# A change to a kernel

A Trainium2 kernel in raw Bass. Each change is traced through the code before it is run; then its result is given, and at the end why.

## The inputs

From the reference program:

~~~python
D_MODEL = 1024
BATCH = 1
SEQ = 256
DEPTH = 2
GRID_W = 64
CTX_LEN = 256
HEAD_DIM = 64
A_HEADS = 8
A_KV_HEADS = 2
A_GROUP = A_HEADS // A_KV_HEADS
B_HEADS = 4
C_GROUPS = 4
C_GROUP_DIM = 64
C_WIDTH = C_GROUPS * C_GROUP_DIM
POOL_WINDOWS = (2, 4, 8, 16)
NA_WIN_ROWS = 8
NA_WIN_COLS = 16
Q_BLOCK = 128
ROPE_THETA = 10000.0
AXIS_ROPE_DIM = HEAD_DIM // 2
N_BRANCHES = 3
D_FF = 2816
N_EXPERTS = 8
TOP_K = 2
D_FF_EXPERT = 3584
N_DENSE_LAYERS = (DEPTH + 1) // 2
N_MOE_LAYERS = DEPTH // 2
EPS = 1e-6
A_Q = A_HEADS * HEAD_DIM
A_KV = A_KV_HEADS * HEAD_DIM
B_W = B_HEADS * HEAD_DIM
IN_SPLITS = (A_Q, A_KV, A_KV, B_W, B_W, B_W, C_WIDTH, N_BRANCHES * D_MODEL)
IN_COLS = sum(IN_SPLITS)
kernel_name = "hybrid_parallel_gqa_natten_pool_moe_diffusion"
_drawn_inputs = setup_inputs
def setup_inputs(seed: int = 0) -> dict:
    key = jax.random.key(seed)
    ks = jax.random.split(key, 32)
    f32 = jnp.float32
    D = D_MODEL
    def nrm(k, shape, scale):
        return jax.random.normal(k, shape, f32) * scale
    return {
        "x": nrm(ks[0], (BATCH, SEQ, D), 1.0),
        "c": nrm(ks[1], (BATCH, D), 1.0),
        "ctx": nrm(ks[2], (BATCH, CTX_LEN, D), 1.0),
        "c_ctx": nrm(ks[3], (D,), 1.0),
        "w_mod": nrm(ks[4], (DEPTH, D, 6 * D), 0.5 * D ** -0.5),
        "b_mod": nrm(ks[5], (DEPTH, 6 * D), 0.02),
        "norm1_g": 1.0 + nrm(ks[6], (DEPTH, D), 0.02),
        "norm2_g": 1.0 + nrm(ks[7], (DEPTH, D), 0.02),
        "w_in": nrm(ks[8], (DEPTH, D, IN_COLS), D ** -0.5),
        "q_norm_g": 1.0 + nrm(ks[9], (DEPTH, HEAD_DIM), 0.02),
        "k_norm_g": 1.0 + nrm(ks[10], (DEPTH, HEAD_DIM), 0.02),
        "na_rel_bias": nrm(ks[11], (DEPTH, B_HEADS, 2 * NA_WIN_ROWS - 1, 2 * NA_WIN_COLS - 1), 0.5),
        "pool_w": nrm(ks[12], (DEPTH, C_GROUPS, C_GROUP_DIM, C_GROUP_DIM), C_GROUP_DIM ** -0.5),
        "pool_scale": 1.0 + nrm(ks[13], (DEPTH, C_WIDTH), 0.1),
        "w_branch_a": nrm(ks[14], (DEPTH, A_Q, D), A_Q ** -0.5),
        "w_branch_b": nrm(ks[15], (DEPTH, B_W, D), B_W ** -0.5),
        "w_branch_c": nrm(ks[16], (DEPTH, C_WIDTH, D), C_WIDTH ** -0.5),
        "w_out": nrm(ks[17], (DEPTH, D, D), D ** -0.5),
        "ffn_w1": nrm(ks[18], (N_DENSE_LAYERS, D, D_FF), D ** -0.5),
        "ffn_w3": nrm(ks[19], (N_DENSE_LAYERS, D, D_FF), D ** -0.5),
        "ffn_w2": nrm(ks[20], (N_DENSE_LAYERS, D_FF, D), D_FF ** -0.5),
        "router_w": nrm(ks[21], (N_MOE_LAYERS, D, N_EXPERTS), D ** -0.5),
        "router_b": nrm(ks[22], (N_MOE_LAYERS, N_EXPERTS), 0.01),
        "moe_w1": nrm(ks[23], (N_MOE_LAYERS, N_EXPERTS, D, D_FF_EXPERT), D ** -0.5),
        "moe_w3": nrm(ks[24], (N_MOE_LAYERS, N_EXPERTS, D, D_FF_EXPERT), D ** -0.5),
        "moe_w2": nrm(ks[25], (N_MOE_LAYERS, N_EXPERTS, D_FF_EXPERT, D), D_FF_EXPERT ** -0.5),
        "final_g": 1.0 + nrm(ks[26], (D,), 0.02),
    }
def setup_inputs(seed=0):
    import zlib
    import numpy as np
    out = dict(_drawn_inputs(seed))
    spreads = {}
    factors = {'norm1_g': 7.039,
     'norm2_g': 3.814,
     'q_norm_g': 8.0,
     'k_norm_g': 8.0,
     'na_rel_bias': 5.724,
     'router_b': 4.63,
     'final_g': 2.79}
    for name, (base, spread) in spreads.items():
        noise = np.random.default_rng([zlib.crc32(name.encode()), seed]).standard_normal(out[name].shape)
        drawn = base * np.exp(spread * noise) if base else spread * noise
        out[name] = __import__('jax').numpy.asarray(drawn.astype(out[name].dtype))
    for name, factor in factors.items():
        out[name] = (out[name] * factor).astype(out[name].dtype)
    return out
~~~

## The kernel

This version passes the check below. Parts that the changes do not touch are left out, as marked.

~~~python
from contextlib import ExitStack
import numpy as np
import concourse.bass as bass
from concourse import mybir
F32 = mybir.dt.float32
F32R = mybir.dt.float32r
I32 = mybir.dt.int32
ALU = mybir.AluOpType
ACT = mybir.ActivationFunctionType
AX = mybir.AxisListType.X
P = 128
D = 1024
DC = D // P
S = 256
T = 2 * S
CTX, LAT = 0, 1
DEPTH = 2
HD = 64
GRID_W = 64
KEY_TILES = T // P
F_DENSE = 2816
FC = F_DENSE // P
PART_CHUNKS = (8, 8, 6)
N_EXPERTS = 8
F_EXPERT = 3584
# ... lines 26 to 31 stand in the diff
MOE_RING = 7
MOE_SPLIT = 4
LO_DVE = 3
BANKS = 5
MASKED = -1e30
CONST_COLS = {}
_at = 0
for _name, _n in (("ident", P), ("ones", P), ("perm", P), ("before", P), ("blk2", 2), ("cos", S), ("sin", S),
                  ("wmask", GRID_W), ("iota", PASSES * SLOTS), ("lower", 64), ("eps", 1), ("fold", 4)):
    CONST_COLS[_name] = (_at, _at + _n)
    _at += _n
N_CONST = _at
VEC_COLS = {}
_at = 0
for _name, _n in (("bmod", 48), ("g1", DC), ("g2", DC), ("gq", 1), ("gk", 1), ("pscale", 2)):
    for _l in range(DEPTH):
        VEC_COLS[_name, _l] = (_at, _at + _n)
        _at += _n
for _name, _n in (("final", DC), ("cond", 2 * DC), ("rw", DC * N_EXPERTS), ("rb", N_EXPERTS)):
    VEC_COLS[_name] = (_at, _at + _n)
    _at += _n
# ... lines 53 to 60 left out
def attention_steps(layer):
    return [(p, t) for p, (_, _, stream) in enumerate(attention_pairs(layer))
# ... lines 63 to 74 left out
def schedule():
# ... lines 76 to 93 left out
    for layer in range(DEPTH):
# ... lines 95 to 129 left out
        if layer == 0:
            for part, n in enumerate(PART_CHUNKS):
# ... lines 132 to 135 left out
                for j in range(4):
                    slabs.append(("w2", part, j))
                    fills.extend(("down", part, j, m) for m in range(2))
# ... lines 139 to 141 left out
    return {k: n for n, k in enumerate(slabs)}, {k: n for n, k in enumerate(fills)}
SLABS, FILLS = schedule()
SPLITS = {k: n for n, k in enumerate(k for k in SLABS if is_split(k))}
SHARED = [("in", 0, 0), ("in", 0, 1)] + [("in", 1, s) for s in range(1, 19)]
SHARED.sort(key=SPLITS.get)
def last_fill(slab):
# ... lines 148 to 162 left out
    return ("down", slab[1], slab[2], 1)
EXPERT_SLABS = []
for _g in range(GROUPS):
    EXPERT_SLABS += [("up", _g, 0), ("up", _g, 1)]
    if _g:
        EXPERT_SLABS.append(("down", _g - 1))
EXPERT_SLABS.append(("down", GROUPS - 1))
EXPERT_AT = {k: n for n, k in enumerate(EXPERT_SLABS)}
# ... lines 171 to 175 left out
for _n in range(STEPS):
    STREAM += [("up", _n, 0), ("up", _n, 1)]
    if _n:
        STREAM.append(("down", _n - 1))
STREAM.append(("down", STEPS - 1))
STREAM_AT = {k: n for n, k in enumerate(STREAM)}
assert len(STREAM) == N_EXPERTS * N_EXPERT_SLABS
SCATTER_AT, TURN_AT, ONEHOT_AT, GATHER_AT = 2, 7, 8, 12
def build(nc, a):
    with ExitStack() as ctx:
        base = -(-nc.sbuf_base // 32) * 32
        def at(name, kb, shape, dt=F32):
            return nc.alloc_sbuf_tensor_at(name, shape, dt, offset=base + -(-int(kb * 1024) // 32) * 32)
        def sem(name):
            return ctx.enter_context(nc.semaphore(name))
# ... lines 191 to 195 left out
        start_slab = [at(f"start_slab{i}", kb, [P, DC, 256]) for i, kb in
                      enumerate((56, 64, 72, 80, 88, 100, 148, 156))]
# ... lines 198 to 216 left out
        PR = at("PR", 164, [P, 2, 2, T])
        PT = at("PT", 172, [P, 4, 4, S])
        QK_SQ = at("QK_SQ", 164, [P, 5, T])
        SQ_SUM = at("SQ_SUM", 176, [P, T])
        SQ = at("SQ", 180, [P, 2, T])
        TMP = at("TMP", 184, [P, 2, T])
        DT = at("DT", 164, [P, 2, T])
        H_NEW = at("H_NEW", 168, [P, 4, T])
        PW = at("PW", 188, [P, 2, P])
        CONST = at("CONST", 189, [P, N_CONST])
        VEC = at("VEC", 195, [P, N_VEC])
        kb = 195 + N_VEC * 4 / 1024
        small = {}
        for name, n in (("cond", 32 * DC), ("modrow", 1024), ("mod0", 96), ("mod1", 96), ("scale1", 2 * DC), ("scale2", 2 * DC),
                        ("rms", 4), ("rrms", 4), ("qks", 40), ("qkr", 40), ("gq8", 1),
                        ("sqrt", 1), ("mx", 48), ("nm", 48), ("rs", 48), ("ri", 48), ("t1", S)):
            kb = -(-kb * 1024 // 32) * 32 / 1024
            small[name] = at(f"s_{name}", kb, [P, n])
            kb += n * 4 / 1024
        assert kb <= 207, kb
        moe_slab = [at(f"moe_slab{i}", 8 * ((i + RING) % MOE_RING), [P, 4, 512]) for i in range(MOE_RING)]
# ... lines 238 to 249 stand in the diff
        SCATTER = at("SCATTER", 179, [SLOTS, S])
        R1 = at("R1", 148, [P, 2, 8])
        CMP = at("CMP", 148.25, [P, 2, 8, 8])
        CMP2 = at("CMP2", 149, [P, 2, 8, 8])
        RANK, SEL, EX, POS1 = (at(n, 149.5 + i / 8, [P, 2, 8]) for i, n in enumerate(
            ("RANK", "SEL", "EX", "POS1")))
        W, POS = (at(n, 150 + i / 8, [P, 2, N_EXPERTS + 1]) for i, n in enumerate(("W", "POS")))
        RM, RSUM, RINV = (at(n, 150.5 + i / 8, [P, 2]) for i, n in enumerate(("RM", "RSUM", "RINV")))
        COUNT = at("COUNT", 151, [P, 8], I32)
        COUNTF = at("COUNTF", 151.125, [P, 8])
        MAXF = at("MAXF", 151.25, [P, 1])
        MAXI = at("MAXI", 151.375, [P, 1], I32)
        OUT = at("OUT", 132, [P, DC, S])
        SQF = at("SQF", 0, [P, DC, S])
        RMSF, RINVF = at("RMSF", 8, [P, S]), at("RINVF", 9, [P, S])
        def const(name, p0=0, p1=P):
            lo, hi = CONST_COLS[name]
            return CONST[p0:p1, lo:hi]
        def vec(name):
            lo, hi = VEC_COLS[name]
            return VEC[:, lo:hi]
        ident, ones, eps = const("ident"), const("ones"), const("eps")
        MOD = [small["mod0"], small["mod1"]]
        def mod_vec(layer, part, chunk, stream):
            col = (part * DC + chunk) * 2 + (1 - stream)
            return MOD[layer][:, col:col + 1]
        bank = [psum(f"bank{i}", [P, 512]) for i in range(BANKS)]
        turned = [psum(f"turned{i}", [P, 512]) for i in range(2)]
        pv_bank = psum("pv_bank", [P, 512])
        consts_in, vecs_in, x_in, pool_in = sem("consts_in"), sem("vecs_in"), sem("x_in"), sem("pool_in")
        slab_in = [sem(f"slab_in{i}") for i in range(RING)]
        start_in = [sem(f"start_in{i}") for i in MOD_AT_START]
        side_in = [sem(f"side_in{i}") for i in range(2)]
        bcast_ready = {k: sem(f"bcast_ready{i}") for i, k in enumerate(((0, 1), (0, 2), (1, 1), (1, 2)))}
        hi_ready, lo_pool, lo_dve = sem("hi_ready"), sem("lo_pool"), sem("lo_dve")
        h_hi_ready, h_lo_ready = ({k: sem(f"{n}{k[0]}{k[1]}") for k in ((0, 1), (0, 2), (1, 1))}
                                  for n in ("h_hi_ready", "h_lo_ready"))
        hid_hi_ready, hid_lo_ready = sem("hid_hi_ready"), sem("hid_lo_ready")
# ... lines 288 to 292 left out
        norms = [(0, 1), (0, 2), (1, 1), (1, 2)]
        sq_ready = {k: sem(f"sq_ready{i}") for i, k in enumerate(norms)}
        sq_summed = {k: sem(f"sq_summed{i}") for i, k in enumerate(norms)}
        stat_ready, final_rms, final_rrms = sem("stat_ready"), sem("final_rms"), sem("final_rrms")
        rrms_ready = {k: sem(f"rrms_ready{i}") for i, k in enumerate(norms)}
        tmp_ready = {k: sem(f"tmp_ready{i}") for i, k in enumerate(norms)}
        h_ready = {k: sem(f"h_ready{i}") for i, k in enumerate(norms)}
        scale_ready = sem("scale_ready")
        qk_sq = [sem(f"qk_sq{l}") for l in L]
        qk_rrms = [sem(f"qk_rrms{l}") for l in L]
        qk_ready = [sem(f"qk_ready{l}") for l in L]
        bias_in, bias_ready = [sem(f"bias_in{l}") for l in L], [sem(f"bias_ready{l}") for l in L]
        pw_in = [sem(f"pw_in{l}") for l in L]
        nm_ready = [sem(f"nm_ready{l}") for l in L]
        p_ready = [sem(f"p_ready{l}") for l in L]
        turned_full = [sem(f"turned_full{l}") for l in L]
        turned_out = [sem(f"turned_out{l}") for l in L]
        pv_full = [sem(f"pv_full{l}") for l in L]
        y_ready = [sem(f"y_ready{l}") for l in L]
        routed = sem("routed")
        ex_ready = sem("ex_ready")
# ... lines 314 to 320 stand in the diff
        slab_used = sem("slab_used")
        se_ready, gt_ready, ge_turned = sem("se_ready"), sem("gt_ready"), sem("ge_turned")
        ge_hi_ready, ge_lo_ready, he_lo_ready = sem("ge_hi_ready"), sem("ge_lo_ready"), sem("he_lo_ready")
        ytok_dve, ytok_act = sem("ytok_dve"), sem("ytok_act")
        scattered, x_added = sem("scattered"), sem("x_added")
        step_over = sem("step_over")
        out_ready, out_pool, out_done = sem("out_ready"), sem("out_pool"), sem("out_done")
        sqf_ready = sem("sqf_ready")
        def acc(key):
            return bank[FILLS[key] % BANKS]
        def wait_full(eng, key):
            n = FILLS[key]
            eng.wait_ge(full[n % BANKS], n // BANKS + 1)
        def wait_taken(eng, key):
            n = FILLS[key]
            eng.wait_ge(free[n % BANKS], n // BANKS + 1)
        def freed(key):
            return free[FILLS[key] % BANKS]
        def wait_parts(eng, key):
            eng.wait_ge(lo_pool, SPLITS[key] + 1)
            if key in SHARED:
                eng.wait_ge(lo_dve, SHARED.index(key) + 1)
        def low_part(eng, engine, key, lo_col, hi_col, done):
# ... lines 344 to 348 left out
            engine.tensor_tensor(lo, raw, hi.bitcast(F32), ALU.subtract).then_inc(done, 1)
# ... lines 350 to 365 left out
        def stream_low_part(eng, engine, k, blocks, done):
# ... lines 367 to 369 left out
            engine.tensor_tensor(moe_lo[n][:, blocks, :], moe_slab[k % MOE_RING][:, blocks, :],
                                 moe_hi[n][:, blocks, :].bitcast(F32), ALU.subtract).then_inc(done, 1)
        def wait_slab_used(eng, k, i):
            eng.wait_ge(slab_used, i * N_EXPERT_SLABS + k + 1)
        def moe_low_part(eng, engine, k, i, blocks, done):
# ... lines 375 to 377 left out
            engine.tensor_tensor(moe_lo[n][:, blocks, :], moe_slab[k % MOE_RING][:, blocks, :],
                                 moe_hi[n][:, blocks, :].bitcast(F32), ALU.subtract).then_inc(done, 1)
        up = [bank[0], bank[1]]
        down = [bank[2], bank[3]]
        gath = [bank[4], turned[0]]
        ge_bank = turned[1]
        wt_bank = pv_bank
        last_gath = gath + [up[1], ge_bank]
# ... lines 386 to 389 left out
        def overflow_steps(eng, most, body, skip, final):
            with eng.If(most > SLOTS):
                eng.wait_ge(out_done, 16 * DC // 2)
                with eng.Fori(0, N_EXPERTS) as e:
                    count = eng.value_load(COUNT[0:1, bass.ds(e, 1)], min_val=0, max_val=S)
                    for again in range(1, PASSES):
                        i = e * (PASSES - 1) + (N_EXPERTS + again - 1)
                        with eng.If(count > SLOTS * again):
# ... lines 398 to 405 left out
        def _(sp):
# ... lines 407 to 461 left out
            def expert_load(k, e):
                kind, g = EXPERT_SLABS[k][:2]
                if kind == "up":
# ... lines 465 to 479 left out
            def stream_load(k):
                kind, n = STREAM[k][:2]
                src, row = (a["moe_up"], (2 * n + STREAM[k][2]) * P) if kind == "up" else (a["moe_w2"], n * P)
# ... lines 483 to 497 left out
            def final(again):
                for c in (0, 6, 2, 4):
# ... lines 500 to 503 left out
                    sp.dma_start(a["out"][:, S * c:S * (c + 2)], OUT[:, c:c + 2, :].rearrange("p k n -> p (k n)"))\
# ... lines 505 to 512 left out
        def _(pool):
# ... lines 514 to 517 left out
            def h_low_parts(key):
                for c in range(DC):
                    pool.wait_ge(h_hi_ready[key], c + 1)
                    nc.gpsimd.tensor_tensor(H_LO[:, c, :], H_NEW[:, c % 4, :], H_HI[:, c, :].bitcast(F32),
                                            ALU.subtract).then_inc(h_lo_ready[key], 1)
# ... lines 523 to 537 left out
            for _ in range(W_IN_GATE + 2, W_IN_GATE + 12):
                next_low_part()
            for _ in range(2):
                next_low_part()
            h_low_parts((0, 2))
            q = 0
            for part, n in enumerate(PART_CHUNKS):
                for s in range(n // 2):
                    next_low_part()
                    for m in range(2):
                        pool.wait_ge(hid_hi_ready, q + 1)
                        nc.gpsimd.tensor_tensor(HID_LO[:, 2 * s + m, :], HID[:, q % 4, :],
                                                HID_HI[:, 2 * s + m, :].bitcast(F32), ALU.subtract)\
                            .then_inc(hid_lo_ready, 1)
                        q += 1
                    next_low_part()
                for j in range(4 if part < len(PART_CHUNKS) - 1 else 2):
                    next_low_part()
            for _ in range(2):
                next_low_part()
            h_low_parts((1, 1))
# ... lines 559 to 564 stand in the diff
            for k in range(len(STREAM)):
                stream_low_part(pool, nc.gpsimd, k, slice(LO_DVE, 4), moe_lo_pool)
            def final(again):
                pool.wait_ge(final_rrms, again + 1)
                for c in LAST_CHUNKS:
                    nc.gpsimd.tensor_tensor(OUT[:, c, :], OUT[:, c, :], RINVF[:], ALU.mult).then_inc(out_pool, 1)
            most = most_tokens(pool)
            final(0)
            overflow_steps(pool, most, expert, lambda: pool.sem_inc(moe_lo_pool, N_EXPERT_SLABS), final)
        @block.tensor
        def _(pe):
            def fill(key):
                n = FILLS[key]
                if n >= BANKS:
                    pe.wait_ge(free[n % BANKS], n // BANKS)
                return bank[n % BANKS]
            def filled(ins, key):
                ins.then_inc(full[FILLS[key] % BANKS], 1)
            def slab(key):
                if is_split(key):
                    wait_parts(pe, key)
# ... lines 586 to 592 left out
            def products(out, lhs, rhs, start, stop):
                if len(lhs) == 1:
                    return mm(out, lhs[0], rhs[0], start=start, stop=stop)
                mm(out, lhs[0], rhs[0], start=start, stop=False)
                mm(out, lhs[0], rhs[1], start=False, stop=False)
                return mm(out, lhs[1], rhs[0], start=False, stop=stop)
            def split_chain(out, pairs):
                last = len(pairs) - 1
                for k, (lhs, rhs) in enumerate(pairs):
                    ins = products(out, lhs, rhs, k == 0, k == last)
                return ins
            def chain(out, pairs):
                last = len(pairs) - 1
                for k, (lhs, rhs) in enumerate(pairs):
# ... lines 607 to 648 left out
            def in_proj(layer):
# ... lines 650 to 652 left out
                def by_feature(name, w, m, c0, c1):
                    out = fill(("in", layer, name))
                    for k in range(DC):
                        ins = products(out[:, 0:c1 - c0], piece(w, ALL, k, slice(P * m, P * m + P)),
                                       piece(h, ALL, k, slice(c0, c1)), k == 0, k == DC - 1)
                    filled(ins, ("in", layer, name))
                def by_token(name, w, tiles, c0, c1):
                    out = fill(("in", layer, name))
                    for n, t in enumerate(tiles):
# ... lines 662 to 669 left out
                for k in range(DC):
                    pe.wait_ge(h_lo_ready[layer, 1], k + 1)
                    for name, w, m, out in outs:
                        ins = products(out[:, 0:hi - lo], piece(w, ALL, k, slice(P * m, P * m + P)),
# ... lines 674 to 733 left out
            def attention(layer):
                pairs, steps = attention_pairs(layer), attention_steps(layer)
                c_lat = lat_col(layer)
                def scores(n):
# ... lines 738 to 749 left out
                    half = [slice(HD * g, HD * g + HD) for g in range(2)]
                    if stream == LAT:
                        for g in range(2):
                            lhs = q[half[g], c_lat + P * t:c_lat + P * t + P]
                            filled(mm(outs[g][:], lhs, keys[g][half[g], :], start=True, stop=True),
                                   ("score", layer, n, g))
                        return
                    for qt in range(2):
                        for g in range(2):
                            ins = mm(outs[g][:, S * qt:S * qt + S], q[half[g], P * qt:P * qt + P],
                                     keys[g][half[g], 0:S], start=True, stop=True)
# ... lines 761 to 804 left out
            def pooling(layer):
# ... lines 806 to 809 left out
                for p in range(2):
                    out = fill(("pool", layer, p))
                    for n, stream in enumerate(streams_of(layer)):
# ... lines 813 to 858 left out
            def feed_forward():
                done = 0
                for part, n in enumerate(PART_CHUNKS):
                    for s in range(n // 2):
                        for name in ("w1", "w3"):
                            w = slab((name, part, s))
                            keys = [(name, part, s, m) for m in range(2)]
                            if (name, part, s) == ("w1", 0, 0):
                                outs = [fill(key) for key in keys]
                                for k in range(DC):
                                    pe.wait_ge(h_lo_ready[0, 2], k + 1)
                                    for m in range(2):
                                        ins = products(outs[m][:], [t[:, k, P * m:P * m + P] for t in w],
# ... lines 872 to 875 left out
                            for m, key in enumerate(keys):
# ... lines 877 to 882 left out
                    for j in range(4):
                        w = [t[:].rearrange("p k n -> p (k n)")[:, 0:n * 256].rearrange("p (k n) -> p k n", k=n)
                             for t in slab(("w2", part, j))]
                        for m in range(2):
                            key = ("down", part, j, m)
# ... lines 888 to 891 left out
            def route():
                logits = [fill(("logit", t)) for t in range(2)]
                tokens = [fill(("turn", i)) for i in range(3)] + [turned[1]]
                for k in range(DC):
# ... lines 896 to 902 left out
                    half, c = divmod(k, 4)
                    for t in range(2):
                        i = 2 * half + t
# ... lines 906 to 908 left out
                        elif c == 3:
                            ins.then_inc(last_turn, 1)
# ... lines 911 to 914 left out
                mm(out[:, 8:16], const("before"), SEL[:, 1, :], start=False, stop=True)
                mm(out[:, 16:24], ones, SEL[:, 0, :], start=True, stop=False)
                filled(mm(out[:, 16:24], ones, SEL[:, 1, :], start=False, stop=True), ("prefix",))
            def gather(n, tokens=(None, None)):
                pe.wait_ge(onehot_ready, n + 1)
                for b in range(2):
                    if tokens[b] is not None:
                        pe.wait_ge(tokens[b], 2)
                    for c in range(4):
                        for t in range(2):
                            ins = mm(gath[b][:, SLOTS * c:SLOTS * c + SLOTS],
                                     HTOK[:, t, P * (4 * b + c):P * (4 * b + c) + P], ONEHOT[:, t, :],
                                     start=t == 0, stop=t == 1)
                    ins.then_inc(gathered, 1)
            def turn_weights(made):
                pe.wait_ge(weighted_ready, made)
                for t in range(2):
                    ins = nc.tensor.transpose(wt_bank[0:SLOTS, P * t:P * t + P], WEIGHTED[:, t, :], ident)
                ins.then_inc(weights_turned, 1)
            def up_half(n, half, w, he, wait_he):
                for kk in range(4):
# ... lines 936 to 942 stand in the diff
                pe.wait_ge(gt_ready, made)
                for m in range(2):
                    ins = nc.tensor.transpose(ge_bank[:, SLOTS * m:SLOTS * m + SLOTS],
                                              GT[:, n % 2, P * m:P * m + P], ident[0:SLOTS, 0:SLOTS])
                ins.then_inc(ge_turned, 1)
            def down_group(n, w, made):
                g = n % GROUPS
# ... lines 950 to 956 stand in the diff
            def scatter_quarter(n, out):
                for c in range(2):
                    col = P * (2 * n + c)
                    ins = mm(out[:, S * c:S * c + S], YTOK[:, col:col + P], SCATTER[:],
                             start=True, stop=True)
                ins.then_inc(scattered, 1)
            def stream():
                def parts(key):
                    k = STREAM_AT[key]
                    pe.wait_ge(moe_lo_dve, k + 1)
                    pe.wait_ge(moe_lo_pool, k + 1)
                    return moe_hi[k % MOE_SPLIT], moe_lo[k % MOE_SPLIT]
                def scatter(e, n):
                    pe.wait_ge(scatter_ready, e + 1)
                    pe.wait_ge(ytok_dve, e + 1)
                    if n >= 2:
                        pe.wait_ge(ytok_act, e + 1)
                        if e < N_EXPERTS - 1:
                            pe.wait_ge(x_added, 4 * e + n - 1)
                    scatter_quarter(n, last_gath[n] if e == N_EXPERTS - 1 else gath[n % 2])
                for n in range(STEPS):
                    e, g = divmod(n, GROUPS)
                    up_half(n, 0, parts(("up", n, 0)), e % 2, 2 * e + 1 if g == 0 else None)
                    if n:
                        turn_hidden(n - 1, n)
                    up_half(n, 1, parts(("up", n, 1)), e % 2, 2 * e + 1 if g == 0 else None)
# ... lines 983 to 990 left out
                    if n:
# ... lines 992 to 994 left out
                        down_group(n - 1, parts(("down", n - 1)), n)
                turn_hidden(STEPS - 1, STEPS)
                down_group(STEPS - 1, parts(("down", STEPS - 1)), STEPS)
                for n in range(4):
                    scatter(N_EXPERTS - 1, n)
            def expert(e, i, again):
# ... lines 1001 to 1007 left out
                for g in range(GROUPS):
                    wait_he = 2 * i + 1 if g == 0 else None
                    up_half(g, 0, parts(("up", g, 0)), 0, wait_he)
                    if g:
                        turn_hidden(g - 1, i * GROUPS + g)
                    up_half(g, 1, parts(("up", g, 1)), 0, wait_he)
                    if g:
                        down_group(g - 1, parts(("down", g - 1)), i * GROUPS + g)
                turn_hidden(GROUPS - 1, i * GROUPS + GROUPS)
                down_group(GROUPS - 1, parts(("down", GROUPS - 1)), i * GROUPS + GROUPS)
# ... lines 1018 to 1029 left out
            mod(1)
            turned_mod(0)
            norm((0, 1), 0, T)
            mod(2)
            mod(3)
            turned_mod(1)
            for layer in L:
                if layer:
                    norm((layer, 1), 0, T)
                in_proj(layer)
                attention(layer)
                pooling(layer)
                merge(layer)
                out_proj(layer)
                if layer == 0:
                    norm((0, 2), 0, T)
                    feed_forward()
                else:
                    norm((1, 2), S, T)
            route()
            for i in range(3):
# ... lines 1051 to 1056 stand in the diff
                             (scattered, 4)):
                    pe.sem_inc(s, n)
            def final(again):
                for c in range(DC):
                    pe.wait_ge(sqf_ready, DC * again + c + 1)
                    ins = mm(up[0][:, 0:S], ones, SQF[:, c, :], start=c == 0, stop=c == DC - 1)
                ins.then_inc(stat_ready, 1)
            final(0)
            most = most_tokens(pe)
            overflow_steps(pe, most, expert, skip, final)
        @block.scalar
        def _(act):
            af = nc.scalar.activation
            hi_of = iter(SPLITS)
            def high_part():
                key = next(hi_of)
                n = SPLITS[key]
                act.wait_ge(slab_in[SLABS[key] % RING], 16 * (SLABS[key] // RING + 1))
                if n >= 2:
                    wait_full(act, last_fill(list(SPLITS)[n - 2]))
                raw, hi = (t[:].rearrange("p k n -> p (k n)")[:, 0:slab_size(key)]
                           for t in (ring[SLABS[key] % RING], w_hi[n % 2]))
                af(hi, raw, ACT.Copy).then_inc(hi_ready, 1)
            def squares(key, lo, hi, chunks, src_ready):
                for c in chunks:
# ... lines 1082 to 1084 left out
                    af(SQ[:, c % 2, 0:hi - lo], XT[:, c, lo:hi], ACT.Square).then_inc(sq_ready[key], 1)
            def norm(key, lo, hi):
                layer, w = key
                af(small["sqrt"][:], eps, ACT.Sqrt)
                wait_full(act, ("stat", key))
                tiles = (hi - lo) // P
                af(small["rms"][:, 0:tiles], acc(("stat", key))[:, 0:tiles], ACT.Sqrt, scale=1.0 / D, bias=eps)\
# ... lines 1092 to 1103 left out
                def h_rounded(c):
                    act.wait_ge(h_ready[key], 2 * (c + 1))
                    af(H_HI[:, c, :], H_NEW[:, c % 4, :], ACT.Copy).then_inc(h_hi_ready[key], 1)
                for c in range(DC):
# ... lines 1108 to 1111 left out
                    for n, stream in enumerate((CTX, LAT) if lo == 0 else (LAT,)):
                        col = 2 * c + (1 - stream)
                        af(dst[:, S * stream:S * stream + S], TMP[:, c % 2, S * n:S * n + S], ACT.Identity,
# ... lines 1115 to 1122 left out
            def in_proj(layer):
# ... lines 1124 to 1126 left out
                def square(j):
                    wait_taken(act, ("in", layer, ("q", j) if j < 4 else ("k", 0)))
                    n = nq if j < 4 else T
                    af(QK_SQ[:, j, 0:n], QK[:, j, 0:n], ACT.Square).then_inc(qk_sq[layer], 1)
# ... lines 1131 to 1138 left out
                for m in range(2):
                    key = ("in", layer, ("bq", m))
                    wait_full(act, key)
                    af(BQ[:, m, 0:nq], acc(key)[:, 0:nq], ACT.Copy, scale=HD ** -0.5).then_inc(freed(key), 1)
# ... lines 1143 to 1145 left out
                af(small["qks"][:, 0:cols], acc(("qkstat", layer))[:, 0:cols], ACT.Sqrt, scale=1.0 / HD, bias=eps)\
                    .then_inc(freed(("qkstat", layer)), 1)
                for m in range(2):
                    key = ("in", layer, ("bk", m))
                    wait_full(act, key)
                    af(BK[:, m, :], acc(key)[:], ACT.Copy).then_inc(freed(key), 1)
                high_part()
                for m in range(2):
                    key = ("in", layer, ("bv", m))
                    wait_full(act, key)
                    af(V[:, 2 * m:2 * m + 2, P:384], acc(key)[:].rearrange("p (t n) -> p t n", t=2), ACT.Copy)\
                        .then_inc(freed(key), 1)
                for m in (range(2) if layer == 0 else (1,)):
                    key = ("in", layer, ("u", m))
                    wait_full(act, key)
                    af(U[:, 2 * m:2 * m + 2, :], acc(key)[:].rearrange("p (t n) -> p t n", t=2), ACT.Copy)\
                        .then_inc(freed(key), 1)
            def attention(layer):
                pairs, steps = attention_pairs(layer), attention_steps(layer)
                def exps(n):
# ... lines 1166 to 1169 left out
                    for g in range(2):
                        key = ("score", layer, n, g)
                        for qt in (t,) if pairs[p][2] == LAT else range(2):
                            lo, hi = (0, T) if pairs[p][2] == LAT else (S * qt, S * qt + S)
                            col = 4 * p + 2 * qt + g
                            ins = af(PR[:, n % 2, g, lo:hi], acc(key)[:, lo:hi], ACT.Exp,
                                     bias=small["nm"][:, col:col + 1], accum_out=small["rs"][:, col:col + 1])
                        ins.then_inc(freed(key), 1)
                def turned_copy(n):
                    p, t = steps[n]
                    for g in range(2):
# ... lines 1181 to 1189 left out
                        af(dst, src, ACT.Copy).then_inc(turned_out[layer], 1)
                def result(p):
# ... lines 1192 to 1195 left out
                    af(Y[:, chunk, col:col + S], pv_bank[:, 0:S], ACT.Copy).then_inc(y_ready[layer], 1)
# ... lines 1197 to 1213 left out
            def pooling(layer):
                nq = S * len(streams_of(layer))
                for p in range(2):
                    key = ("pool", layer, p)
                    wait_full(act, key)
                    af(DT[:, p, 0:nq], acc(key)[:, 0:nq], ACT.Copy).then_inc(freed(key), 1)
                for p in range(2):
# ... lines 1221 to 1223 left out
                    af(Y[:, 6 + p, 0:nq], acc(key)[:, 0:nq], ACT.Copy, scale=VEC[:, lo:lo + 1])\
                        .then_inc(freed(key), 1)
            def merge(layer):
                nq = S * len(streams_of(layer))
                for j in range(4):
                    for b in range(3):
                        for m in range(2):
# ... lines 1231 to 1235 left out
                            af(GATE[:, i, 0:nq], acc(key)[:, 0:nq], ACT.Sigmoid).then_inc(freed(key), 1)
                        if 3 * j + b < 10:
                            high_part()
            def feed_forward():
                before = None
                q = 0
                for part, n in enumerate(PART_CHUNKS):
                    for s in range(n // 2):
                        for m in range(2):
                            key = ("w1", part, s, m)
                            wait_full(act, key)
                            if before:
                                wait_taken(act, before + (m,))
                            af(SILU[:, m, :], acc(key)[:], ACT.Silu).then_inc(freed(key), 1)
                        before = ("w3", part, s)
                        high_part()
                        for m in range(2):
                            wait_taken(act, before + (m,))
                            af(HID_HI[:, 2 * s + m, :], HID[:, q % 4, :], ACT.Copy).then_inc(hid_hi_ready, 1)
                            q += 1
                        high_part()
                    for j in range(4 if part < len(PART_CHUNKS) - 1 else 2):
                        high_part()
# ... lines 1259 to 1272 stand in the diff
            def half_tokens():
                af(YTOK[:, 512:1024], down[1][0:SLOTS, :], ACT.Copy).then_inc(ytok_act, 1)
            def stream_high(k):
                wait_stream_slab(act, k)
                if k >= MOE_SPLIT:
                    act.wait_ge(slab_used, k - MOE_SPLIT + 1)
                af(moe_hi[k % MOE_SPLIT][:], moe_slab[k % MOE_RING][:], ACT.Copy).then_inc(moe_hi_ready, 1)
            def stream():
                def high(key):
                    if STREAM_AT[key] >= MOE_SPLIT:
                        stream_high(STREAM_AT[key])
                for n in range(STEPS):
                    e, g = divmod(n, GROUPS)
                    if n >= 2:
                        high(("down", n - 1))
                    if n:
                        turned_hidden(n - 1, n)
                    if e and g == 1:
                        act.wait_ge(slab_used, STREAM_AT["down", n - 2] + 1)
                        half_tokens()
                    if g == TURN_AT + 1:
                        scatter_matrix(e)
                    if n + 1 < STEPS:
                        high(("up", n + 1, 0))
                    else:
                        high(("down", n))
                    if g == GATHER_AT + 1 and e + 1 < N_EXPERTS:
                        gathered_out(e + 1, (e + 1) % 2)
                    act.wait_ge(slab_used, STREAM_AT["up", n, 1] + 1)
                    silu(n)
                    if n + 1 < STEPS:
                        high(("up", n + 1, 1))
                    if n == 0:
                        high(("down", 0))
                turned_hidden(STEPS - 1, STEPS)
                act.wait_ge(slab_used, STREAM_AT["down", STEPS - 1] + 1)
                half_tokens()
            def expert(e, i, again):
                def high(key):
# ... lines 1312 to 1315 left out
                    af(moe_hi[k % MOE_SPLIT][:], moe_slab[k % MOE_RING][:], ACT.Copy).then_inc(moe_hi_ready, 1)
                high(("up", 0, 0))
                gathered_out(i, 0)
                high(("up", 0, 1))
                scatter_matrix(i)
                for g in range(GROUPS):
                    if g:
                        if g >= 2:
                            high(("down", g - 1))
                        turned_hidden(g - 1, i * GROUPS + g)
                    if g + 1 < GROUPS:
                        high(("up", g + 1, 0))
                    wait_slab_used(act, EXPERT_AT["up", g, 1], i)
                    silu(g)
                    if g + 1 < GROUPS:
                        high(("up", g + 1, 1))
                    if g == 0:
                        high(("down", 0))
                high(("down", GROUPS - 1))
# ... lines 1335 to 1339 left out
            af(small["cond"][:].rearrange("p (k n) -> p k n", n=32)[:, :, 0:2],
# ... lines 1341 to 1343 left out
            for layer in L:
# ... lines 1345 to 1364 left out
                if layer == 0:
                    feed_forward()
                    def down_added(c):
                        wait_taken(act, ("down", 2, c // 2, c % 2))
# ... lines 1369 to 1372 left out
            for t in range(2):
                key = ("turn", t)
                wait_full(act, key)
                af(HTOK[:, t, 0:512], acc(key)[:], ACT.Copy).then_inc(htok_act, 1)
# ... lines 1377 to 1380 left out
            af(EX[:], R1[:], ACT.Exp).then_inc(ex_ready, 1)
# ... lines 1382 to 1388 left out
            def final(again):
                for c in range(DC):
                    act.wait_ge(x_added, 4 * N_EXPERTS * PASSES if again else 4 * (N_EXPERTS - 1) + c // 2 + 1)
                    af(SQF[:, c, :], XT[:, c, S:T], ACT.Square).then_inc(sqf_ready, 1)
                lo = VEC_COLS["final"][0]
                for c in LAST_CHUNKS:
                    af(OUT[:, c, :], XT[:, c, S:T], ACT.Copy, scale=VEC[:, lo + c:lo + c + 1])
                act.wait_ge(stat_ready, again + 1)
                af(RMSF[:], up[0][:, 0:S], ACT.Sqrt, scale=1.0 / D, bias=eps).then_inc(final_rms, 1)
            af(RMSF[:, 0:1], eps, ACT.Sqrt)
# ... lines 1399 to 1402 left out
        def _(dve):
# ... lines 1404 to 1464 left out
            def residuals(layer, part, keys, norm_key):
                for c, key in enumerate(keys):
# ... lines 1467 to 1600 left out
            def residual(layer, part, key, c):
                streams = streams_of(layer)
                wait_full(dve, key)
                for n, stream in enumerate(streams):
# ... lines 1605 to 1608 left out
            def feed_forward():
                q = 0
                for part, n in enumerate(PART_CHUNKS):
# ... lines 1612 to 1621 left out
                    residuals(0, 5, [("down", part, c // 2, c % 2) for c in range(DC)], (1, 1) if part == 2 else None)
            def route():
# ... lines 1624 to 1642 left out
                v.tensor_tensor(lg[:], lg[:], RM[:].unsqueeze(2).to_broadcast([P, 2, 8]), ALU.subtract)\
# ... lines 1644 to 1654 left out
                for i in range(2, 4):
# ... lines 1656 to 1659 left out
                    else:
                        dve.wait_ge(last_turn, 1)
# ... lines 1662 to 1665 left out
                        dve.sem_inc(freed(("turn", i)), 1)
                dve.wait_ge(ex_ready, 1)
                link(v.tensor_tensor(EX[:], EX[:], SEL[:], ALU.mult))
                link(v.tensor_reduce(RSUM[:], EX[:], AX, ALU.add))
                link(v.reciprocal(RINV[:], RSUM[:]))
                link(v.tensor_tensor(W[:, :, 0:8], EX[:], RINV[:].unsqueeze(2).to_broadcast([P, 2, 8]), ALU.mult))
                v.tensor_copy(COUNT[:], COUNTF[:]).then_inc(counts_ready, 1)
                link(v.reduce_max(MAXF[:], COUNTF[:], AX))
                v.tensor_copy(MAXI[:], MAXF[:]).then_inc(counts_ready, 1)
                weighted(0)
            def onehot(e, again=0):
                iota = const("iota")[:, SLOTS * again:SLOTS * (again + 1)]
                for t in range(2):
                    ins = v.tensor_scalar(ONEHOT[:, t, :], iota, POS[:, t, bass.ds(e, 1)], None, ALU.is_equal)
                ins.then_inc(onehot_ready, 1)
            def weighted(e, again=0):
                iota = const("iota")[:, SLOTS * again:SLOTS * (again + 1)]
                for t in range(2):
                    ins = v.tensor_scalar(WEIGHTED[:, t, :], iota, POS[:, t, bass.ds(e, 1)],
                                          W[:, t, bass.ds(e, 1)], ALU.is_equal, ALU.mult)
                ins.then_inc(weighted_ready, 1)
# ... lines 1687 to 1700 stand in the diff
                    .then_inc(gt_ready, 1)
            def half_tokens():
                v.tensor_copy(YTOK[:, 0:512], down[0][0:SLOTS, :]).then_inc(ytok_dve, 1)
            def add_quarter(n, made, src):
                dve.wait_ge(scattered, made)
                for c in range(2):
                    x = XT[:, 2 * n + c, S:T]
                    ins = v.scalar_tensor_tensor(x, src[:, S * c:S * c + S],
                                                 mod_vec(1, 5, 2 * n + c, LAT), x, ALU.mult, ALU.add)
                ins.then_inc(x_added, 1)
            def stream():
                def low(key):
                    stream_low_part(dve, v, STREAM_AT[key], slice(0, LO_DVE), moe_lo_dve)
                for n in range(STEPS):
                    e, g = divmod(n, GROUPS)
                    if n >= 2:
                        low(("down", n - 1))
                    if n:
                        turned_hidden(n - 1, n)
                    if e and g == 1:
                        dve.wait_ge(slab_used, STREAM_AT["down", n - 2] + 1)
                        half_tokens()
                    if n + 1 < STEPS:
                        low(("up", n + 1, 0))
                    else:
                        low(("down", n))
# ... lines 1727 to 1729 left out
                    if n + 1 < STEPS:
                        low(("up", n + 1, 1))
                    if n == 0:
                        low(("down", 0))
# ... lines 1734 to 1744 left out
                dve.wait_ge(slab_used, STREAM_AT["down", STEPS - 1] + 1)
# ... lines 1746 to 1749 left out
            def expert(e, i, again):
# ... lines 1751 to 1754 left out
                low(("up", 0, 0))
                gathered_out(i, 0)
                low(("up", 0, 1))
                for g in range(GROUPS):
                    if g:
                        if g >= 2:
                            low(("down", g - 1))
                        turned_hidden(g - 1, i * GROUPS + g)
                    if g + 1 < GROUPS:
                        low(("up", g + 1, 0))
                    gated(g, i * GROUPS + g + 1)
                    if g + 1 < GROUPS:
                        low(("up", g + 1, 1))
                    if g == 0:
                        low(("down", 0))
                low(("down", GROUPS - 1))
# ... lines 1771 to 1800 left out
            def skip():
                for s, n in ((onehot_ready, 1), (weighted_ready, 1), (moe_lo_dve, N_EXPERT_SLABS), (he_lo_ready, 2), (gt_ready, GROUPS),
                             (ge_lo_ready, GROUPS), (ytok_dve, 1), (x_added, 4)):
                    dve.sem_inc(s, n)
            def final(again):
# ... lines 1806 to 1809 left out
                for c in range(LAST_CHUNKS[0]):
                    v.scalar_tensor_tensor(OUT[:, c, :], XT[:, c, S:T], VEC[:, lo + c:lo + c + 1], RINVF[:],
# ... lines 1812 to 1814 left out
def constants():
# ... lines 1816 to 1839 left out
    put("iota", np.arange(PASSES * SLOTS))
# ... lines 1841 to 1845 left out
    for g, w in enumerate((2, 4, 8, 16)):
# ... lines 1847 to 1860 left out
def layout(x, c, ctx, c_ctx, w_mod, b_mod, norm1_g, norm2_g, w_in, q_norm_g, k_norm_g, na_rel_bias, pool_w,
# ... lines 1862 to 1874 left out
    for part, n in enumerate(PART_CHUNKS):
# ... lines 1876 to 1924 left out
~~~

## The check

Each version is built for the chip and then run in the instruction-level simulator with its race detector on. The run must end, and the outputs must be finite and agree with the reference within bounds. A version can fail by a data race, a semaphore race, a deadlock, NaN or inf, wrong values, a read of memory that it has not written, or a refusal by the build. The simulator fills memory that was never written with NaN and refuses most reads of bytes that still belong to an earlier tile.

## Change 1, to the kernel above

~~~diff
--- before.py
+++ after.py
@@ -26,6 +26,7 @@
 GROUPS = F_EXPERT // 256
 SLOTS = 96
 PASSES = -(-S // SLOTS)
+WIDE = P - SLOTS
 EPS = 1e-6
 SLAB = 2048
 RING = 3
@@ -238,12 +239,12 @@
         moe_hi = [at(f"moe_hi{i}", 56 + 8 * i, [P, 4, 512], F32R) for i in range(MOE_SPLIT)]
         moe_lo = [at(f"moe_lo{i}", kb_, [P, 4, 512], F32R) for i, kb_ in enumerate((88, 96, 104, 180))]
         HTOK = at("HTOK", 152, [P, 2, D])
-        HE_HI = at("HE_HI", 132, [P, 2, DC, SLOTS], F32R)
-        HE_LO = at("HE_LO", 138, [P, 2, DC, SLOTS], F32R)
+        HE_HI, HE_LO = (at(n, kb_, [P, 2, 2, 4 * SLOTS + WIDE], F32R) for n, kb_ in (("HE_HI", 132), ("HE_LO", 138.5)))
+        he_pads = [at(f"he_pad{i}", kb_, [P, 4, 4 * SLOTS + WIDE]) for i, kb_ in enumerate((132, 138.5))]
         SE = at("SE", 166, [SLOTS, 2, 256])
         GT = at("GT", 168, [SLOTS, 2, 256])
-        GE_HI = at("GE_HI", 170, [P, 2, 2, SLOTS], F32R)
-        GE_LO = at("GE_LO", 171.5, [P, 2, 2, SLOTS], F32R)
+        GE_HI, GE_LO = (at(n, kb_, [P, 2, 2 * SLOTS + WIDE], F32R) for n, kb_ in (("GE_HI", 160), ("GE_LO", 162)))
+        ge_pads = [at(f"ge_pad{i}", kb_, [P, 2, 2 * SLOTS + WIDE]) for i, kb_ in enumerate((160, 162))]
         YTOK = at("YTOK", 173, [SLOTS, D])
         ONEHOT = at("ONEHOT", 177, [P, 2, SLOTS])
         WEIGHTED = at("WEIGHTED", 178, [P, 2, SLOTS])
@@ -314,7 +315,7 @@
         sel_ready, counts_ready = sem("sel_ready"), sem("counts_ready")
         moe_in = [sem(f"moe_in{i}") for i in range(MOE_RING)]
         onehot_ready, gathered, he_ready = sem("onehot_ready"), sem("gathered"), sem("he_ready")
-        weighted_ready = sem("weighted_ready")
+        weighted_ready, pads_ready = sem("weighted_ready"), sem("pads_ready")
         last_turn, htok_act, htok_dve = sem("last_turn"), sem("htok_act"), sem("htok_dve")
         weights_turned, scatter_ready = sem("weights_turned"), sem("scatter_ready")
         moe_hi_ready, moe_lo_dve, moe_lo_pool = sem("moe_hi_ready"), sem("moe_lo_dve"), sem("moe_lo_pool")
@@ -559,6 +560,10 @@
             for _ in range(2, 19):
                 next_low_part()
             assert next(lo_of, None) is None
+            pool.wait_ge(last_turn, 1)
+            for pads, n in ((he_pads, 4 * SLOTS), (ge_pads, 2 * SLOTS)):
+                for t in pads:
+                    nc.gpsimd.memset(t[:, :, n:n + WIDE], 0.0).then_inc(pads_ready, 1)
             def expert(e, i, again):
                 for k in range(N_EXPERT_SLABS):
                     moe_low_part(pool, nc.gpsimd, k, i, slice(LO_DVE, 4), moe_lo_pool)
@@ -936,7 +941,7 @@
                     k = 4 * half + kk
                     if wait_he is not None:
                         pe.wait_ge(he_lo_ready, wait_he + half)
-                    ins = products(up[n % 2][0:SLOTS, :], (HE_HI[:, he, k, :], HE_LO[:, he, k, :]),
+                    ins = products(up[n % 2][:], [t[:, he, half, SLOTS * kk:SLOTS * kk + P] for t in (HE_HI, HE_LO)],
                                    [t[:, kk, :] for t in w], k == 0, k == DC - 1)
                 ins.then_inc(slab_used, 1)
             def turn_hidden(n, made):
@@ -950,7 +955,7 @@
                 pe.wait_ge(ge_lo_ready, made)
                 for k in range(2):
                     for half in range(2):
-                        ins = products(down[half][0:SLOTS, :], (GE_HI[:, n % 2, k, :], GE_LO[:, n % 2, k, :]),
+                        ins = products(down[half][:], [t[:, n % 2, SLOTS * k:SLOTS * k + P] for t in (GE_HI, GE_LO)],
                                        [t[:, 2 * k + half, :] for t in w],
                                        g == 0 and k == 0, g == GROUPS - 1 and k == 1)
                 ins.then_inc(slab_used, 1)
@@ -1051,6 +1056,7 @@
                 wait_taken(pe, ("turn", i))
             wait_taken(pe, ("prefix",))
             gather(0, (htok_act, htok_dve))
+            pe.wait_ge(pads_ready, 4)
             stream()
             def skip():
                 for s, n in ((gathered, 2), (weights_turned, 1), (slab_used, N_EXPERT_SLABS), (ge_turned, GROUPS),
@@ -1259,14 +1265,14 @@
             def gathered_out(n, he):
                 for b in range(2):
                     act.wait_ge(gathered, 2 * n + b + 1)
-                    af(HE_HI[:, he, 4 * b:4 * b + 4, :],
+                    af(HE_HI[:, he, b, 0:4 * SLOTS].rearrange("p (c n) -> p c n", c=4),
                        gath[b][:, 0:4 * SLOTS].rearrange("p (c n) -> p c n", c=4), ACT.Copy).then_inc(he_ready, 1)
             def scatter_matrix(e):
                 act.wait_ge(weights_turned, e + 1)
                 af(SCATTER[:], wt_bank[0:SLOTS, 0:S], ACT.Copy).then_inc(scatter_ready, 1)
             def turned_hidden(n, made):
                 act.wait_ge(ge_turned, made)
-                af(GE_HI[:, n % 2, :, :], ge_bank[:, 0:2 * SLOTS].rearrange("p (m n) -> p m n", m=2), ACT.Copy)\
+                af(GE_HI[:, n % 2, 0:2 * SLOTS].rearrange("p (m n) -> p m n", m=2), ge_bank[:, 0:2 * SLOTS].rearrange("p (m n) -> p m n", m=2), ACT.Copy)\
                     .then_inc(ge_hi_ready, 1)
             def silu(n):
                 af(SE[:, n % 2, :], up[n % 2][0:SLOTS, 0:256], ACT.Silu).then_inc(se_ready, 1)
@@ -1687,14 +1693,14 @@
             def gathered_out(n, he):
                 for b in range(2):
                     dve.wait_ge(he_ready, 2 * n + b + 1)
-                    v.tensor_tensor(HE_LO[:, he, 4 * b:4 * b + 4, :],
+                    v.tensor_tensor(HE_LO[:, he, b, 0:4 * SLOTS].rearrange("p (c n) -> p c n", c=4),
                                     gath[b][:, 0:4 * SLOTS].rearrange("p (c n) -> p c n", c=4),
-                                    HE_HI[:, he, 4 * b:4 * b + 4, :].bitcast(F32), ALU.subtract)\
+                                    HE_HI[:, he, b, 0:4 * SLOTS].bitcast(F32).rearrange("p (c n) -> p c n", c=4), ALU.subtract)\
                         .then_inc(he_lo_ready, 1)
             def turned_hidden(n, made):
                 dve.wait_ge(ge_hi_ready, made)
-                v.tensor_tensor(GE_LO[:, n % 2, :, :], ge_bank[:, 0:2 * SLOTS].rearrange("p (m n) -> p m n", m=2),
-                                GE_HI[:, n % 2, :, :].bitcast(F32), ALU.subtract).then_inc(ge_lo_ready, 1)
+                v.tensor_tensor(GE_LO[:, n % 2, 0:2 * SLOTS].rearrange("p (m n) -> p m n", m=2), ge_bank[:, 0:2 * SLOTS].rearrange("p (m n) -> p m n", m=2),
+                                GE_HI[:, n % 2, 0:2 * SLOTS].bitcast(F32).rearrange("p (m n) -> p m n", m=2), ALU.subtract).then_inc(ge_lo_ready, 1)
             def gated(n, made):
                 dve.wait_ge(se_ready, made)
                 v.tensor_tensor(GT[:, n % 2, :], SE[:, n % 2, :], up[n % 2][0:SLOTS, 256:512], ALU.mult)\
~~~

### Trace

1. Hunks in order.
   - Constants: `WIDE = P - SLOTS` = 32.
   - Buffers: HE_HI/HE_LO become `[P, 2, 2, 416]` at 132 and 138.5. GE_HI/GE_LO become `[P, 2, 224]` at 160 and 162. Aliases `he_pads` and `ge_pads` are added.
   - Semaphore `pads_ready` is added.
   - Pool: a wait on `last_turn`, then four memsets of pad columns.
   - PE `up_half`: the output is all 128 rows of `up[n % 2]`, with 128-column weight windows.
   - PE `down_group`: the same for `down[half]` and GE.
   - PE: `pe.wait_ge(pads_ready, 4)` before `stream()`.
   - ACT and DVE: `gathered_out` and `turned_hidden` write through the new shapes.

2. Extents. HE per partition is 2·2·416·4 = 6656 bytes = 6.5 KiB, so HE_HI takes 132 to 138.5 and HE_LO takes 138.5 to 145. R1 begins at 148 and HTOK takes 152 to 160. GE is 2·224·4 = 1792 bytes, so the tiles take 160 to 161.75 and 162 to 163.75, below SE at 166. All offsets are multiples of 32 bytes. Among the printed routing and expert buffers (RANK to MAXI 149.5 to about 151.4, YTOK 173 to 177, moe_lo[3] 180 to 188) none meets these ranges except OUT, 132 to 140. The dense tensors of lines 198 to 216 are left out, so what else aliases 160 to 164 cannot be named; `start_slab` 7 reaches 156 to 164, and it belongs to the start of the run.

3. Are the windows in bounds? HE: `SLOTS * kk : SLOTS * kk + P`. At kk=0 it is 0:128, at kk=1 96:224, at kk=3 288:416, exactly the row's end. GE: k=0 gives 0:128 and k=1 gives 96:224, exactly the end. Every index fits. The partition dim is still dim 0, and only the free dim is windowed.

4. What do the extra 32 weight columns do? A matmul computes lhsT.T @ rhs, so weight column j affects output row j alone. Columns 0 to 95 are the same tokens as before; 96 to 127 are the next chunk's first 32 slots or the pad. Those values land in rows 96 to 127. Readers are `up[n % 2][0:SLOTS, 0:256]`, `up[n % 2][0:SLOTS, 256:512]`, `down[1][0:SLOTS, :]` and `down[0][0:SLOTS, :]`, so rows 96 to 127 are never used. They stay finite because tokens, weights and zeros are finite.

5. Who writes each window before the first read? For e=0, half=0: ACT writes `HE_HI[:, 0, 0, 0:384]` in one instruction, DVE writes the matching HE_LO and increments `he_lo_ready`, and PE waits for 2·0+1+0 = 1. Half 1 waits for 2. The neighbour chunk in a window lies in the same half, hence in the same instruction. At e=1 the waits are 3 and 4 on he=1; at e=7 they are 15 and 16. At kk=3 the tail 384:416 is pad. For GE both m blocks are written by one ACT and one DVE instruction, and PE waits `ge_lo_ready` for `made`; k=1 adds the pad 192:224.

6. Do the memsets cover every pad? `he_pad` is `[P, 4, 416]`, whose four rows are the flattened (he, half) rows of HE; columns 384:416 are cleared in all four. `ge_pad` is `[P, 2, 224]`, and 192:224 is cleared in both rows. Two aliases of each make four memsets and four increments. PE waits for 4 after `gather(0, ...)` and before any `up_half`. Only Pool increments and the target is the full total, so no subset can satisfy it. Each semaphore fires on its instruction's completion; the Trainium skill's GPSIMD page says writes count as complete when the data has landed in SBUF.

7. Can a memset destroy live data? Bytes 132 to 145 may hold the normalised input of the route. Pool waits for `last_turn`, which PE attaches at `elif c == 3`, on the fourth token bank, for k=7 the last transpose of the loop. The tensor engine page states that matmuls start and complete in program order, so all logit products and earlier transposes have then finished reading. What remains in route uses SEL, `ones` and `const("before")`. ACT and DVE then fill HTOK (152 to 160) and the small tiles from 148 up, outside the pads. H_LO writes by Pool precede through the PE chain that consumed them. Dense readers feed merge, projection and norm, whose results precede these transposes.

8. Could the new Pool wait deadlock? Before it, `assert next(lo_of, None) is None` shows every low part of the dense schedule has been issued, and `h_low_parts((1, 1))` is done. So PE's dense work and route need nothing further from Pool. What follows on Pool is `stream_low_part`, awaited by PE in `parts` inside `stream()`, after route. `last_turn` therefore arrives without Pool and no cycle closes. A second waiter beside DVE's `dve.wait_ge(last_turn, 1)` consumes nothing.

9. Do pad writes race the ACT and DVE writes? Those write 0:384 and 0:192; the memsets write 384:416 and 192:224. The bytes are disjoint, so their lack of order is harmless.

10. PSUM rows 96 to 127 are newly written in banks 0 to 3. Old dense uses of those banks were full-height. Before the stream PE waits for turns 0 to 2 and the prefix taken; the prefix itself follows from the logits. For reuse of `up[n % 2]`, `turn_hidden(n - 2, n - 1)` waited `gt_ready` n-1 one trip earlier, so `gated(n-2)` and its preceding silu are finished. The down banks keep their start condition `g == 0 and k == 0` and their order with `half_tokens`; any wait in lines 983 to 994 guarded quadrants 0 to 2 of the same accumulation already. Each chain stays in one bank with its first matmul clearing the four quadrants it writes.

11. OUT at 132 to 140 overlaps HE as before, now HE_LO from 138.5. Its writers in `final(0)` follow the last `x_added`, hence the last scatter and all up products. In the overflow path, the HE_HI pads then hold finite OUT values. `overflow_steps` waits `out_done` on each engine first, and those columns only reach unused rows. No re-zeroing is required for correctness.

12. Operand legality. `HE_HI[:, he, b, 0:384].rearrange("p (c n) -> p c n", c=4)` is `[P, 4, 96]`, matching the PSUM source. DVE has one PSUM tensor input, within the PSUM page's limit, and SBUF inputs at partition 0. Pool touches SBUF only. Matmul output is 128 rows by 512 fp32, one bank. The pads are written through F32 aliases and read as F32R zeros; zero needs no rounding. One semaphore more, on the printed names, stays clear of the 256 on the core, of which some are reserved.

13. Weighing. No printed line yields a fault. The riskiest access is the early Pool memset into reused bytes, closed by `pool.wait_ge(last_turn, 1)` for 132 to 145; for 160 to 164 the tensor list is partly unseen, though everything dense precedes that same increment. The window reads close with `pe.wait_ge(pads_ready, 4)`. The forecast is a pass.

Verdict before the run: it passes the check (chance of passing: 86 in 100).

### Result

The version read memory that it had not written, or went out of bounds.

~~~text
RuntimeError: Attempt to read data for sbuf tensor HE_HI_130 (id: 87) accessed memory that's potentially conflicting with
  - he_pad0_132 (line 189, 
~~~

## Trying a fix

A read through `HE_HI` met bytes that belong to `he_pad0`, the alias laid over it at 132; the message is cut after `line 189`, before any further tile. Pool clears columns 384:416 through `he_pads`, so ownership passes to the alias. ACT then writes only 0:384 through `HE_HI`. The first window reaching pad bytes is kk=3, 288:416, in `up_half`. The `he_pads` line and its memset set this off; `HE_LO`, `GE_HI` and `GE_LO` repeat it. A repair can zero the pads through the tensors read, as F32R. Pool's proven F32R-output subtract does this with `ident` minus itself. The overflow path holds the same slip: `OUT` at 132 to 140 takes pad bytes that no later write returns, so `OUT` moves to 16, over dead `moe_slab6`.

~~~diff
--- before.py
+++ after.py
@@ -241,9 +241,7 @@
         HTOK = at("HTOK", 152, [P, 2, D])
         HE_HI, HE_LO = (at(n, kb_, [P, 2, 2, 4 * SLOTS + WIDE], F32R) for n, kb_ in (("HE_HI", 132), ("HE_LO", 138.5)))
-        he_pads = [at(f"he_pad{i}", kb_, [P, 4, 4 * SLOTS + WIDE]) for i, kb_ in enumerate((132, 138.5))]
         SE = at("SE", 166, [SLOTS, 2, 256])
         GT = at("GT", 168, [SLOTS, 2, 256])
         GE_HI, GE_LO = (at(n, kb_, [P, 2, 2 * SLOTS + WIDE], F32R) for n, kb_ in (("GE_HI", 160), ("GE_LO", 162)))
-        ge_pads = [at(f"ge_pad{i}", kb_, [P, 2, 2 * SLOTS + WIDE]) for i, kb_ in enumerate((160, 162))]
         YTOK = at("YTOK", 173, [SLOTS, D])
         ONEHOT = at("ONEHOT", 177, [P, 2, SLOTS])
@@ -261,5 +259,5 @@
         MAXF = at("MAXF", 151.25, [P, 1])
         MAXI = at("MAXI", 151.375, [P, 1], I32)
-        OUT = at("OUT", 132, [P, DC, S])
+        OUT = at("OUT", 16, [P, DC, S])
         SQF = at("SQF", 0, [P, DC, S])
         RMSF, RINVF = at("RMSF", 8, [P, S]), at("RINVF", 9, [P, S])
@@ -562,7 +560,8 @@
             assert next(lo_of, None) is None
             pool.wait_ge(last_turn, 1)
-            for pads, n in ((he_pads, 4 * SLOTS), (ge_pads, 2 * SLOTS)):
-                for t in pads:
-                    nc.gpsimd.memset(t[:, :, n:n + WIDE], 0.0).then_inc(pads_ready, 1)
+            pads = [t[:, r // 2, r % 2, 4 * SLOTS:4 * SLOTS + WIDE] for t in (HE_HI, HE_LO) for r in range(4)]
+            pads += [t[:, r, 2 * SLOTS:2 * SLOTS + WIDE] for t in (GE_HI, GE_LO) for r in range(2)]
+            for pad in pads:
+                nc.gpsimd.tensor_tensor(pad, ident[:, 0:WIDE], ident[:, 0:WIDE], ALU.subtract).then_inc(pads_ready, 1)
             def expert(e, i, again):
                 for k in range(N_EXPERT_SLABS):
@@ -1057,5 +1056,5 @@
             wait_taken(pe, ("prefix",))
             gather(0, (htok_act, htok_dve))
-            pe.wait_ge(pads_ready, 4)
+            pe.wait_ge(pads_ready, 12)
             stream()
             def skip():
~~~

Every pad is now written and read through one tensor. Four rows in each HE tile and two in each GE tile make 8 + 4 = 12 increments, the new target. `ident` is finite and was read by the transposes before `last_turn`. `OUT` fills 16 to 24, dead once the last `x_added` arrives, as `SQF` at 0 already assumes. Left are the unseen tensors around 145 to 148 and 160 to 164; a pass remains likely. Chance of passing: 83 in 100.

The patched version passed the check.

The run confirms that clearing the pads through the tensors PE reads ends the refusal. The same zeros land at the same addresses, so only the check's ownership rule is newly met, and nothing of the change is given up. The patched version was not run on a chip. That the transposes read `ident` before `last_turn` rests on left-out lines. The move of `OUT` was not tested alone; no result shows an overflow pass.

## Why change 1 failed

The rule that decides the case is the check's refusal to read bytes that belong to another tile: ownership follows the tensor written, not the address. Before the change `gathered_out` wrote every HE byte under the names that PE reads.

On a chip the zeros lie at the same addresses and `pe.wait_ge(pads_ready, 4)` orders them before the read. Pad columns reach only rows 96 to 127, which nobody reads.

The trace in hindsight. Step 6 went wrong: "`he_pad` is `[P, 4, 416]`, whose four rows are the flattened (he, half) rows of HE". Its address arithmetic and count are right, but it assumed that bytes written under one name count as written under another. Step 12 repeats this: "written through F32 aliases and read as F32R zeros".

Step 11 is false for the same reason: "No re-zeroing is required for correctness". By values it holds, but for the checker the HE_HI pads would belong to OUT in an overflow pass, since they are written only once. The patched version lacks this fault, with OUT at 16.

Step 13's "No printed line yields a fault" falls with step 6, as does its claim that the window reads close with `pe.wait_ge(pads_ready, 4)`: that wait orders the memsets before the reads but leaves the pads under the other name. Steps 3, 4 and 9 hold: the windows fit, the extra columns reach unused rows, and the pad bytes are disjoint from the ACT and DVE writes.

To carry over. When a change fills part of a buffer through a second tensor at the same address, check that every byte read was last written under the name that reads it. Do so again for bytes written only once when a later tensor overlaps them.
